# A change to a kernel

A Trainium2 kernel in raw Bass. Each change is traced through the code before it is run; then its result is given, and at the end why.

## The inputs

From the reference program:

~~~python
D_MODEL = 2048
BATCH = 1
SEQ = 256
DEPTH = 2
HEAD_DIM = 64
BLOCK = 128
WINDOW = 128
A_HEADS = D_MODEL // HEAD_DIM
A_KV_HEADS = 4
A_GROUP = A_HEADS // A_KV_HEADS
A_Q_DIM = A_HEADS * HEAD_DIM
A_KV_DIM = A_KV_HEADS * HEAD_DIM
B_HEADS = D_MODEL // HEAD_DIM
B_DIM = B_HEADS * HEAD_DIM
REL_BUCKETS = 32
REL_MAX_DIST = 128
D_FF = 5632
CONV_WIDTH = 3
LN_EPS = 1e-5
ALPHA = (2 * DEPTH) ** 0.25
BETA = (8 * DEPTH) ** -0.25
SCALE = HEAD_DIM ** -0.5
N_A_LAYERS = (DEPTH + 1) // 2
N_B_LAYERS = DEPTH // 2
kernel_name = 'hybrid_swa_sink_fox_convffn_deepnorm'
_drawn_inputs = setup_inputs
def setup_inputs(seed: int = 0) -> dict:
    key = jax.random.key(seed)
    ks = jax.random.split(key, 20)
    nrm = jax.random.normal
    f32 = jnp.float32
    x = nrm(ks[0], (BATCH, SEQ, D_MODEL), f32)
    din = D_MODEL ** -0.5
    a_w_qkv = jnp.concatenate([
        nrm(ks[1], (N_A_LAYERS, D_MODEL, A_Q_DIM), f32) * din,
        nrm(ks[2], (N_A_LAYERS, D_MODEL, A_KV_DIM), f32) * din,
        nrm(ks[3], (N_A_LAYERS, D_MODEL, A_KV_DIM), f32) * (din * BETA)], axis=-1)
    a_w_o = nrm(ks[4], (N_A_LAYERS, A_Q_DIM, D_MODEL), f32) * (A_Q_DIM ** -0.5 * BETA)
    a_sinks = nrm(ks[5], (N_A_LAYERS, A_HEADS), f32) * 0.5
    rel_bias = nrm(ks[6], (REL_BUCKETS, A_HEADS), f32) * 0.5
    b_w_qkvf = jnp.concatenate([
        nrm(ks[7], (N_B_LAYERS, D_MODEL, B_DIM), f32) * din,
        nrm(ks[8], (N_B_LAYERS, D_MODEL, B_DIM), f32) * din,
        nrm(ks[9], (N_B_LAYERS, D_MODEL, B_DIM), f32) * (din * BETA),
        nrm(ks[10], (N_B_LAYERS, D_MODEL, B_HEADS), f32) * (din * 0.5)], axis=-1)
    b_f_bias = 3.0 + 0.5 * nrm(ks[11], (N_B_LAYERS, B_HEADS), f32)
    b_w_o = nrm(ks[12], (N_B_LAYERS, B_DIM, D_MODEL), f32) * (B_DIM ** -0.5 * BETA)
    ffn_w_up = nrm(ks[13], (DEPTH, D_MODEL, 2 * D_FF), f32) * (din * BETA)
    ffn_conv_w = nrm(ks[14], (DEPTH, CONV_WIDTH, 2 * D_FF), f32) * (CONV_WIDTH ** -0.5)
    ffn_conv_b = nrm(ks[15], (DEPTH, 2 * D_FF), f32) * 0.02
    ffn_w_down = nrm(ks[16], (DEPTH, D_FF, D_MODEL), f32) * (D_FF ** -0.5 * BETA)
    ln_g = 1.0 + 0.02 * nrm(ks[17], (DEPTH, 2, D_MODEL), f32)
    ln_b = 0.02 * nrm(ks[18], (DEPTH, 2, D_MODEL), f32)
    return {'x': x, 'a_w_qkv': a_w_qkv, 'a_w_o': a_w_o, 'a_sinks': a_sinks, 'rel_bias': rel_bias,
            'b_w_qkvf': b_w_qkvf, 'b_f_bias': b_f_bias, 'b_w_o': b_w_o,
            'ffn_w_up': ffn_w_up, 'ffn_conv_w': ffn_conv_w, 'ffn_conv_b': ffn_conv_b,
            'ffn_w_down': ffn_w_down, 'ln_g': ln_g, 'ln_b': ln_b}
def setup_inputs(seed=0):
    import zlib
    import numpy as np
    out = dict(_drawn_inputs(seed))
    spreads = {}
    factors = {'a_sinks': 30.76, 'rel_bias': 3.714, 'b_f_bias': 34.2, 'ffn_conv_b': 8.0}
    for name, (base, spread) in spreads.items():
        noise = np.random.default_rng([zlib.crc32(name.encode()), seed]).standard_normal(out[name].shape)
        drawn = base * np.exp(spread * noise) if base else spread * noise
        out[name] = __import__('jax').numpy.asarray(drawn.astype(out[name].dtype))
    for name, factor in factors.items():
        out[name] = (out[name] * factor).astype(out[name].dtype)
    return out
~~~

## The kernel

This version passes the check below. Parts that the changes do not touch are left out, as marked.

~~~python
import math
from contextlib import ExitStack
import concourse.bass as bass
from concourse import mybir
FP32 = mybir.dt.float32
F32R = mybir.dt.float32r
ALU = mybir.AluOpType
ACT = mybir.ActivationFunctionType
P = 128
D = 2048
SEQ = 256
MT = SEQ // P
# ... lines 13 to 15 left out
HD = 64
HEADS = D // HD
# ... lines 18 to 22 left out
KT = D // P
FT = D_FF // P
HG = 8
GROUPS = HEADS // HG
UP_PAIRS = D_FF // COLS
OUT_GROUPS = D // COLS
RING = 4
AHEAD = 3
LOW_AHEAD = 2
HALVED = 3
X_PIECES = [slice(0, 2 * P), slice(2 * P, COLS)] + [slice(i * COLS, (i + 1) * COLS) for i in range(1, D // COLS)]
ALPHA = (2 * DEPTH) ** 0.25
SCALE = HD ** -0.5
LN_EPS = 1e-5
DVE_FULL = (0, 1, 2, 4, 6)
# ... lines 38 to 46 stand in the diff
CH_A_Q = CH_A_KV + KC
CH_O = [CH_A_Q + GROUPS * KC]
CH_UP = [CH_O[0] + OUT_GROUPS * KC]
CH_DOWN = [CH_UP[0] + 2 * UP_PAIRS * KC]
CH_B = CH_DOWN[0] + OUT_GROUPS * FC
CH_O.append(CH_B + 3 * GROUPS * KC)
CH_UP.append(CH_O[1] + OUT_GROUPS * KC)
CH_DOWN.append(CH_UP[1] + 2 * UP_PAIRS * KC)
CH_END = CH_DOWN[1] + OUT_GROUPS * FC
TURN_A_KV = 0
TURN_A_Q = (2, 0)
TURN_O = [tuple(t + GROUPS // 2 for t in TURN_A_Q)]
TURN_UP = [tuple(t + 2 for t in TURN_O[0])]
TURN_DOWN = [tuple(t + UP_PAIRS for t in TURN_UP[0])]
TURN_B = tuple(t + 2 for t in TURN_DOWN[0])
TURN_O.append((TURN_B[0] + 2 * GROUPS, TURN_B[1] + GROUPS))
TURN_UP.append(tuple(t + 2 for t in TURN_O[1]))
TURN_DOWN.append(tuple(t + UP_PAIRS for t in TURN_UP[1]))
LATE = KT - KT // GROUPS
OUT_DONE = 2 * KT - KT // GROUPS
# ... lines 67 to 72 left out
class Links:
    def __init__(self, eng, sem):
        self.eng, self.sem, self.base, self.n = eng, sem, 0, 0
    def link(self, ins):
        ins.then_inc(self.sem, 1)
        self.n += 1
        self.eng.wait_ge(self.sem, self.base + self.n)
    def enter(self, i, per):
        self.start, self.per = self.n + (self.base if isinstance(self.base, int) else 0), per
        self.base, self.n = i * per + self.start, 0
    def leave(self, turns):
        assert self.n == self.per, (self.n, self.per)
        self.base, self.n = self.start + turns * self.per, 0
def trunk(nc, x, a_w_qkv, a_w_o, a_sinks, rel_bias, b_w_qkvf, b_f_bias, b_w_o,
          ffn_w_up, ffn_conv_w, ffn_conv_b, ffn_w_down, ln_g, ln_b, out):
    ctx = ExitStack()
    with ctx:
        def sb(name, shape, dt=FP32, where=ctx):
            return where.enter_context(nc.sbuf_tensor(name, shape, dt))
        def sem(name):
            return ctx.enter_context(nc.semaphore(name))
        ident = sb("ident", [P, P])
# ... lines 95 to 97 left out
        mv = sb("mv", [P, MT, 2])
        eps = sb("eps", [P, 1])
        sd = sb("sd", [P, MT])
        rstd = sb("rstd", [P, 3, MT])
        mark = sb("mark", [P, HG])
        nmr = sb("nmr", [P, MT])
        warm = sb("warm", [P, 1])
        sb("fill_to_res", [P, (1920 - 1784) // 4])
        res = sb("res", [P, MT, D])
        raw = sb("raw", [P, RING, 2, COLS])
        w_hi = sb("w_hi", [P, RING, 2, COLS], F32R)
        w_lo = sb("w_lo", [P, RING, 2, COLS], F32R)
        with ExitStack() as first:
            tok = sb("tok", [P, MT, COLS], FP32, first)
        with ExitStack() as later:
# ... lines 113 to 119 stand in the diff
        lnp = sb("lnp", [P, 2, COLS])
        convcol = sb("convcol", [P, DEPTH, 4, 2 * FT])
        sb("fill_to_xh", [P, 320])
        with ExitStack() as first:
            xh_all = sb("xh", [P, PLACED], F32R, first)
        with ExitStack() as later:
            gain = sb("gain", [P, D], FP32, later)
            rows = sb("rows", [P, D], FP32, later)
        xh_hold = sb("xh_hold", [P, PLACED])
        with ExitStack() as first:
            xl_all = sb("xl", [P, PLACED], F32R, first)
        with ExitStack() as later:
            rows_hi = sb("rows_hi", [P, D], F32R, later)
            rows_lo = sb("rows_lo", [P, D], F32R, later)
        xl_hold = sb("xl_hold", [P, PLACED])
        with ExitStack() as mix:
            oh = sb("oh", [P, KT, SEQ], F32R, mix)
            ol = sb("ol", [P, KT, SEQ], F32R, mix)
            bias = sb("bias", [P, HG, SPAN], FP32, mix)
            qT = sb("qT", [P, 4, SEQ], FP32, mix)
            kT = sb("kT", [P, 4, SEQ], FP32, mix)
# ... lines 141 to 147 stand in the diff
            den = sb("den", [P, 2, MT * 4], FP32, mix)
            rden = sb("rden", [P, 2, MT * 4], FP32, mix)
            sinks = sb("sinks", [P, 2, HEADS], FP32, mix)
            relT = sb("relT", [BUCKETS, HEADS], FP32, mix)
            reld = sb("reld", [HEADS, SPAN], FP32, mix)
            wf = sb("wf", [P, KT, HEADS], FP32, mix)
            wf2 = sb("wf2", [P, KT, 2, HEADS], F32R, mix)
            fbc = sb("fbc", [HEADS, 1], FP32, mix)
            fs = [sb(f"fs{i}", [HEADS, SEQ], FP32, mix) for i in range(9)]
            cumq = sb("cumq", [P, MT, HEADS], FP32, mix)
        hid_h = sb("hid_h", [P, FT, SEQ], F32R)
        hid_l = sb("hid_l", [P, FT, SEQ], F32R)
        xhs, xls = ([t[:, at:at + KT * SEQ].rearrange("p (k t) -> p k t", t=SEQ) for at in PLACES] for t in (xh_all, xl_all))
        ps = ctx.enter_context(nc.psum_tensor("ps", [P, 8, COLS], FP32))
        S_BANK, O_BANK, PT_BANK, X_BANK = 4, 6, 7, 4
# ... lines 163 to 184 left out
        ident_ready = sem("ident_ready")
        par_turned = sem("par_turned")
        par_ready = sem("par_ready")
        xt_turned = sem("xt_turned")
        xt_full = sem("xt_full")
        first_turned = sem("first_turned")
        again_turned = sem("again_turned")
        first_full = sem("first_full")
        first_high = sem("first_high")
        first_low = sem("first_low")
        xt_high = sem("xt_high")
        xt_low = sem("xt_low")
        scores_ready = sem("scores_ready")
        scores_used = sem("scores_used")
        probs_ready = sem("probs_ready")
# ... lines 200 to 210 stand in the diff
        bias_ready = sem("bias_ready")
        sinks_ready = sem("sinks_ready")
        esinks_ready = sem("esinks_ready")
        conv_started = sem("conv_started")
        silu_done = sem("silu_done")
        prod_ready = sem("prod_ready")
        hid_high = sem("hid_high")
        hid_low = sem("hid_low")
        cw_ready = sem("cw_ready")
        eps_ready = sem("eps_ready")
        var_ready = sem("var_ready")
        sd_ready = sem("sd_ready")
        norm_ready = sem("norm_ready")
        z0_ready = sem("z0_ready")
        z1_ready = sem("z1_ready")
# ... lines 226 to 248 left out
        dve_own = sem("dve_own")
# ... lines 250 to 256 left out
        half_rows = [slice(0, HD), slice(HD, P)]
        def score_bank(j, idle):
            return (S_BANK, S_BANK + 1, 2 * idle, 2 * idle + 1)[j % 4]
        def turned_bank(j):
            return (PT_BANK, S_BANK, S_BANK + 1, O_BANK)[j % 4]
        def backwards(src):
            return src.rearrange("p (b t) -> p b t", t=P)[:, :, ::-1]
# ... lines 264 to 269 left out
        def _(sp):
# ... lines 271 to 287 left out
            with sp.Fori(0, GROUPS) as n:
                load_group(wa, n * COLS, n * (KC // 4) + CH_A_Q // 4, 0, KC)
            for l in range(DEPTH):
                if l == 1:
                    with sp.Fori(0, GROUPS) as n:
# ... lines 293 to 295 left out
                for loc, (i, k) in enumerate(WOVEN_OUT[::2]):
# ... lines 297 to 314 left out
        def _(gp):
            own = Links(gp, gp_own)
            own.link(gp.memset(ident[:, :], 0.0))
            gp.affine_select(out=ident[:, :], in_=ident[:, :], compare_op=ALU.not_equal, fill=1.0, base=0,
# ... lines 319 to 321 left out
            gp.dma_start(sinks[:, 0, :], a_sinks[0:1, :].to_broadcast([P, HEADS])).then_inc(gp_in, 16)
# ... lines 323 to 330 left out
            for i, src in enumerate((ln_g, ln_b)):
                gp.dma_start(cu[64 * i:64 * i + 64, 0, 0:P], src.rearrange("l s (k p) -> (l s k) p", p=P)).then_inc(par_in, 16)
            own.link(gp.memset(reld[:, :], MASKED))
            gp.wait_ge(gp_in, 32)
            gp.tensor_scalar(sinks[:, 1, :], sinks[:, 0, :], -1.0, None, ALU.mult).then_inc(sinks_ready, 1)
            for b in range(BUCKETS):
                ds_ = [d for d in range(P) if bucket(d) == b]
                lo, n = 2 * P - 1 - ds_[-1], len(ds_)
                last = gp.tensor_copy(reld[:, lo:lo + n], relT[:, b:b + 1].to_broadcast([HEADS, n]))
            own.link(last)
            gp.dma_start(rel_dram, reld[:, :]).then_inc(rel_out, 16)
            gp.wait_ge(rel_out, 16)
            for n in range(GROUPS):
                if n:
                    gp.wait_ge(scores_used, n * HG)
                off = n * (HG * SPAN)
                for lo, hi, at in ((P, SPAN, 0), (0, P, P)):
                    gp.dma_start(bias[:, :, lo:hi], bass.AP(rel_dram.tensor, off + at, [[1, P], [SPAN, HG], [1, hi - lo]])).then_inc(gp_in, 16)
                gp.wait_ge(gp_in, n * 32 + 64)
                gp.sem_inc(bias_ready, 1)
            gp_loads = 32 + 32 * GROUPS
            def scale_piece(l, s, count, i, loads):
                row_g, row_b = ln_g[l, s:s + 1, :], ln_b[l, s:s + 1, :]
                cols = slice(i * COLS, (i + 1) * COLS)
                gp.dma_start(lnp[:, 0, :], row_g[:, cols].to_broadcast([P, COLS])).then_inc(gp_in, 16)
                gp.dma_start(lnp[:, 1, :], row_b[:, cols].to_broadcast([P, COLS])).then_inc(gp_in, 16)
                gp.wait_ge(xt_low, KC * (count + 2))
                gp.wait_ge(gp_in, loads)
                for m in range(MT):
                    last = gp.tensor_tensor(res[:, m, cols], res[:, m, cols], lnp[:, 0, :], ALU.mult)
                own.link(last)
# ... lines 362 to 392 left out
            for n in range(GROUPS):
                gp.wait_ge(scores_used, n * HG + GROUPS * HG)
                off = n * (HG * SEQ)
                gp.dma_start(bias[:, :, P:SPAN], bass.AP(cum_dram.tensor, off, [[0, P], [SEQ, HG], [1, 2 * P]])).then_inc(gp_in, 16)
                gp.dma_start(bias[:, :, 0:P], bass.AP(cum_dram.tensor, off, [[0, P], [SEQ, HG], [1, P]])).then_inc(gp_in, 16)
                gp.wait_ge(gp_in, n * 64 + (gp_loads + 32))
                def add_query(a, m):
                    return gp.tensor_tensor(bias[:, :, a:a + P], bias[:, :, a:a + P],
                                            cumq[:, m, bass.ds(n * HG, HG)].unsqueeze(2).to_broadcast([P, HG, P]), ALU.add)
                add_query(P, 1)
                for a in (0, 2 * P):
                    last = gp.affine_select(out=bias[:, :, a:a + P], in_=bias[:, :, a:a + P], compare_op=ALU.is_ge,
                                            fill=MASKED, base=0, pattern=[[0, HG], [-1, P]], channel_multiplier=1)
                own.link(last)
                add_query(0, 0)
                own.link(add_query(2 * P, 1))
                gp.sem_inc(bias_ready, 1)
                scale_piece(0, 1, 1, n, n * 64 + (gp_loads + 64))
            gp_loads += 64 * GROUPS
# ... lines 412 to 414 left out
            gp.dma_start(gain[:, :], ln_g[1, 1:2, :].to_broadcast([P, D])).then_inc(full_in, 16)
            gp.memset(coef[:, :, :], 0.0)
            own.link(gp.memset(rows[:, :], 0.0))
            for row, src in ((0, ln_g), (32, ln_g), (96, ln_b)):
                gp.dma_start(rows[row:row + 1, :], src[1, 1:2, :]).then_inc(rows_in, 16)
            gp.memset(coef[:, :, 96:97], 1.0).then_inc(coef_ready, 1)
        @block.scalar
        def _(act):
            own = Links(act, act_own)
            def load_table(func):
                own.link(act.activation(warm[:, :], ident[:, 0:1], func))
# ... lines 426 to 429 left out
            load_table(ACT.Copy)
            def split_half(c, a):
# ... lines 432 to 435 left out
                act.activation(w_hi[:, c, a], raw[:, c, a], ACT.Copy).then_inc(high_ready if a else half_high, 1)
            def split(b4, loc):
# ... lines 438 to 446 left out
                act.activation(w_hi[:, loc % RING], raw[:, loc % RING], ACT.Copy).then_inc(high_ready, 1)
# ... lines 448 to 465 left out
            def xt_evacuate(xi, l, s, g):
                xh = xhs[xi]
                if xi == 0:
                    act.wait_ge(xt_turned, g + 1)
                    src = ps[:, X_BANK + g % 4, :].rearrange("p (a t) -> p a t", a=2)
                else:
# ... lines 472 to 479 left out
                    src = cg[:, 2 * (g % 2):2 * (g % 2) + 2, :]
                    if g in DVE_FULL:
                        act.wait_ge(xt_full, FULLS * (xi - 1) + DVE_FULL.index(g) + 1)
                    else:
# ... lines 484 to 489 left out
                        own.link(last)
                act.activation(xh[:, 2 * g:2 * g + 2, :], src, ACT.Copy).then_inc(xt_high, 1)
            def q_copy(s):
                act.activation(qT[:, 0:2, :].rearrange("p a (m t) -> p (a m) t", t=P), backwards(bank(s, 0)), ACT.Copy, scale=SCALE)\
                   .then_inc(acc_free[s][0], 1)
            def turned_copy(dst, s, scale=1.0):
                act.activation(dst[:, 0:2, :], bank(s, 0).rearrange("p (a t) -> p a t", a=2), ACT.Copy, scale=scale)\
                   .then_inc(acc_free[s][0], 1)
            def exponentials(s, hc):
                act.wait_ge(scores_used, hc + s + 1)
                q, j = s // 4, s % 4
                act.activation(prob[:, s % 4, 0:P], prob[:, s % 4, 0:P], ACT.Exp, scale=-1.0, bias=nmax[:, 0, s:s + 1],
                               accum_out=rsum[:, q, 0, j:j + 1])
                act.activation(prob[:, s % 4, P:SPAN], prob[:, s % 4, P:SPAN], ACT.Exp, scale=-1.0, bias=nmax[:, 1, s:s + 1],
                               accum_out=rsum[:, q, 1, j:j + 1]).then_inc(probs_ready, 1)
            def sink_exponentials(q, hc):
                act.wait_ge(sinks_ready, 1)
                for j in range(4):
# ... lines 508 to 521 stand in the diff
                for q in range(2):
                    at = SCORES_AT[q]
                    if k == at + 1:
                        exponentials(4 * q, hc)
                    if k == at + 2:
                        exponentials(4 * q + 1, hc)
                        exponentials(4 * q + 2, hc)
                    if k == at + 3:
# ... lines 530 to 543 stand in the diff
            def normalise(i):
                cols = slice(i * 2 * P, (i + 1) * 2 * P)
                act.activation(res[:, 0, cols], res[:, 0, cols], ACT.Identity, scale=rstd[:, 2, 0:1],
                               bias=nmr[:, 0:1]).then_inc(z0_ready, 1)
            def norm_and_first(xi, l, s):
                layer_norm(xi)
                act.wait_ge(norm_ready, xi)
                for i in range(2):
                    normalise(i)
                xt_evacuate(xi, l, s, 0)
                for i in range(2, 6):
                    normalise(i)
                xt_evacuate(xi, l, s, 1)
                for i in range(6, KC):
                    normalise(i)
            def mixer_a():
# ... lines 560 to 562 left out
                for k in slots(CH_A_Q // 4, 0):
                    if k == 0:
                        act.wait_ge(chunks_used, CH_A_Q)
                        act.activation(vv[:, 0, 0:KV_HEADS * HD], bank(0, 0)[:, KV_HEADS * HD:], ACT.Copy)
                        both = tok[:, 0, :].rearrange("p (h c d) -> p h c d", c=2, d=HD)
                        for c in range(2):
                            last = act.activation(both[:, :, c, :], bank(0, 0)[:, 0:KV_HEADS * HD].rearrange("p (h d) -> p h d", d=HD), ACT.Copy)
# ... lines 570 to 573 left out
                def turn(n, b4, nk=KT):
                    act.wait_ge(chunks_used, CH_A_Q + n * KC)
                    q_copy(n % 2)
                    for k in slots(b4, 0, nk):
                        attention_slot(k, (n - 1) * HG, (n - 1) * 2, (n - 1) * 4, True)
                for n in range(1, GROUPS):
                    turn(n, (CH_A_Q + n * KC) // 4)
                turn(GROUPS, CH_O[0] // 4, 2 * KT)
            def mixer_b():
                def turn(n, b4, first=False, nk=KT):
                    if not first:
                        load_table(ACT.Exp)
                        act.wait_ge(pv_done, n * HG + (GROUPS - 1) * HG)
                        act.wait_ge(chunks_used, n * (3 * KC) + CH_B)
                        act.activation(vv[:, 1, :], bank(0, 1), ACT.Copy).then_inc(acc_free[0][1], 1)
                    for k in slots(b4, 0, nk):
                        if first:
                            if k % 2 == 0 and k // 2 + 2 < KC:
                                xt_evacuate(2, 0, 1, k // 2 + 2)
                            if k == 13:
                                act.wait_ge(wf_in, 32)
                                act.activation(wf2[:, :, 0, :], wf[:, :, :], ACT.Copy).then_inc(wf_high, 1)
                            continue
                        attention_slot(k, (n + (GROUPS - 1)) * HG, (n + (GROUPS - 1)) * 2, (n - 1) * 4, False)
# ... lines 598 to 613 left out
                with act.Fori(0, GROUPS - 1) as i:
                    own.enter(i, 1)
                    turn(i + 1, i * (3 * KC // 4) + (CH_B + 3 * KC) // 4)
                    own.leave(GROUPS - 1)
                turn(GROUPS, CH_O[1] // 4, nk=2 * KT)
# ... lines 619 to 626 left out
            def up_finish(k, l, n):
                if k in (1, 3):
                    conv(cu, 1, l, n, k - 1, hid_low, n + l * UP_PAIRS)
                if k == 9:
                    act.wait_ge(prod_ready, n + (l * UP_PAIRS + 1))
                    act.activation(hid_h[:, bass.ds(n * 4, 4), :], cu[:, :, :], ACT.Copy).then_inc(hid_high, 1)
            def mlp(l):
# ... lines 634 to 659 left out
                for i in range(2):
                    cols = slice(i * D // 2, (i + 1) * D // 2)
                    act.activation(rows_hi[:, cols], rows[:, cols], ACT.Copy).then_inc(rows_high, 1)
# ... lines 663 to 665 left out
            act.activation(xhs[0][:, 0, :], ps[:, FIRST_BANK, 0:SEQ], ACT.Copy).then_inc(x0_high, 1)
            split_half(0, 0)
            act.wait_ge(xt_turned, 1)
            act.activation(xhs[0][:, 1, :], ps[:, X_BANK, SEQ:2 * SEQ], ACT.Copy).then_inc(xt_high, 1)
# ... lines 670 to 689 left out
            act.activation(coefT[:, :], ps[:, X_BANK, 0:SEQ], ACT.Copy).then_inc(coefT_ready, 1)
# ... lines 691 to 696 left out
        def _(dve):
            own = Links(dve, dve_own)
# ... lines 699 to 735 left out
            def xt_evacuate(xi, l, s, g):
                xh, xl = xhs[xi], xls[xi]
                if xi == 0:
                    src = ps[:, X_BANK + g % 4, :].rearrange("p (a t) -> p a t", a=2)
# ... lines 740 to 748 left out
                else:
                    src = cg[:, 2 * (g % 2):2 * (g % 2) + 2, :]
                high = xh[:, 2 * g:2 * g + 2, :].bitcast(FP32)
                dve.wait_ge(xt_high, KC * xi + g + 1)
                dve.tensor_tensor(xl[:, 2 * g:2 * g + 2, :], src, high, ALU.subtract).then_inc(xt_low, 1)
            def full_tile(l, s, k, b):
                return dve.tensor_scalar(cg[:, k % 4, :], ps[:, b, (k % 2) * SEQ:(k % 2 + 1) * SEQ],
                                         lncol[:, 0, l, s, k:k + 1], lncol[:, 1, l, s, k:k + 1], ALU.mult, ALU.add)
# ... lines 757 to 777 left out
            def q_copy(s):
                dve.tensor_scalar(qT[:, 2:4, :].rearrange("p a (m t) -> p (a m) t", t=P), backwards(bank(s, 1)), SCALE, None, ALU.mult)\
                   .then_inc(acc_free[s][1], 1)
            def turned_copy(dst, s, scale=None):
                src = bank(s, 1).rearrange("p (a t) -> p a t", a=2)
                if scale is None:
                    dve.tensor_copy(dst[:, 2:4, :], src).then_inc(acc_free[s][1], 1)
                else:
                    dve.tensor_scalar(dst[:, 2:4, :], src, scale, None, ALU.mult).then_inc(acc_free[s][1], 1)
            def reduce_scores(s, hc, group, sink, idle):
                if s == 0:
                    dve.wait_ge(bias_ready, group + 1)
                    if sink:
# ... lines 791 to 795 left out
                src = ps[:, score_bank(s, idle), :]
                for m, (lo, hi) in enumerate(((0, P), (P, SPAN))):
                    last = dve.tensor_tensor_reduce(out=prob[:, s % 4, lo:hi], in0=src[:, lo:hi], in1=bias[:, s, lo:hi],
                                                    scale=-1.0, scalar=sinks[:, 1, hc + s:hc + s + 1] if sink else -MASKED,
                                                    op0=ALU.add, op1=ALU.min, accum_out=nmax[:, m, s:s + 1])
                last.then_inc(scores_used, 1)
            def copy_probs(j, hc):
                dve.wait_ge(probsT_turned, hc + (j + 1))
                if j >= 4:
                    dve.wait_ge(pv_done, hc + 4)
                dve.tensor_copy(probT[:, j % 4, :], ps[:, turned_bank(j), 0:SPAN]).then_inc(probsT_ready, 1)
            def one_over_sums(q, hc, sink):
                dve.wait_ge(probs_ready, hc + 4 * (q + 1))
                if sink:
                    dve.wait_ge(esinks_ready, hc // 4 + q + 1)
                d = rsum[:, q].rearrange("p m j -> p (m j)")
# ... lines 812 to 831 stand in the diff
            def attention_slot(k, hc, quads, kt, group, sink, idle):
                for q in range(2):
                    at = SCORES_AT[q]
                    if k == at:
                        reduce_scores(4 * q, hc, group, sink, idle)
                        reduce_scores(4 * q + 1, hc, group, sink, idle)
                    if k == at + 1:
# ... lines 839 to 858 stand in the diff
            def residual(s, turn, used, n, pieces, tile0=0):
                if pieces:
                    dve.wait_ge(res_ready, pieces)
                cols = bass.ds(n * COLS, COLS)
                for m in range(MT):
                    if tile0:
                        dve.wait_ge(last_left if m else last_tile0, tile0)
                    else:
                        dve.wait_ge(chunks_used, used)
                    dve.scalar_tensor_tensor(res[:, m, cols], res[:, m, cols], ALPHA, bank(s, m), ALU.mult, ALU.add)\
                       .then_inc(acc_free[s][m], 1)
                    dve.wait_ge(acc_free[s][m], turn + 1)
                    if m == 0:
                        last = dve.bn_stats(stats[:, 0, bass.ds(n, 1), :].rearrange("p a b -> p (a b)"), res[:, 0, cols])
                        if tile0:
                            own.link(last)
                            last = dve.bn_aggr(mv[:, 0, :], stats[:, 0, 0:OUT_GROUPS, :].rearrange("p a b -> p (a b)"))
                    for half in range(2 if m == 1 else 0):
# ... lines 877 to 882 left out
                        if half == 0:
                            own.link(last)
# ... lines 885 to 895 left out
            def layer_norm(xi, last):
                own.link(last)
                dve.bn_aggr(mv[:, 1, :], stats[:, 1, :, :].rearrange("p a b -> p (a b)")).then_inc(var_ready, 1)
                dve.wait_ge(sd_ready, xi)
                own.link(dve.reciprocal(rstd[:, 0, :], sd[:, :]))
                own.link(dve.scalar_tensor_tensor(rstd[:, 1, :], rstd[:, 0, :], -0.5, rstd[:, 0, :], ALU.mult, ALU.mult))
                own.link(dve.scalar_tensor_tensor(rstd[:, 1, :], mv[:, :, 1], LN_EPS, rstd[:, 1, :], ALU.add, ALU.mult))
                own.link(dve.scalar_tensor_tensor(rstd[:, 2, :], rstd[:, 1, :], 1.5, rstd[:, 0, :], ALU.add, ALU.mult))
                dve.scalar_tensor_tensor(nmr[:, :], mv[:, :, 0], -1.0, rstd[:, 2, :], ALU.mult, ALU.mult).then_inc(norm_ready, 1)
                dve.wait_ge(norm_ready, xi)
            def normalise(i):
                cols = slice(i * 2 * P, (i + 1) * 2 * P)
                dve.tensor_scalar(res[:, 1, cols], res[:, 1, cols], rstd[:, 2, 1:2], nmr[:, 1:2], ALU.mult, ALU.add)\
# ... lines 909 to 921 left out
            def mixer_a():
# ... lines 923 to 925 left out
                for k in slots(CH_A_Q // 4, 0):
                    if k == 0:
                        dve.wait_ge(chunks_used, CH_A_Q)
                        dve.tensor_copy(vv[:, 1, 0:KV_HEADS * HD], bank(0, 1)[:, KV_HEADS * HD:])
                        both = tok[:, 1, :].rearrange("p (h c d) -> p h c d", c=2, d=HD)
                        for c in range(2):
                            last = dve.tensor_copy(both[:, :, c, :], bank(0, 1)[:, 0:KV_HEADS * HD].rearrange("p (h d) -> p h d", d=HD))
# ... lines 933 to 942 left out
                def turn(n, b4, nk=KT):
                    dve.wait_ge(chunks_used, CH_A_Q + n * KC)
                    q_copy(n % 2)
                    for k in slots(b4, 0, nk):
                        attention_slot(k, (n - 1) * HG, (n - 1) * 2, (n - 1) * 4, n - 1, True, n % 2)
                        if k == OUT_DONE:
                            out_residual(0, 0)
                for n in range(1, GROUPS):
                    turn(n, (CH_A_Q + n * KC) // 4)
                turn(GROUPS, CH_O[0] // 4, 2 * KT)
            def decay(k):
                z, nabs, e, u, lnu, d, zero, cum, ncum = fs
                if k == 3:
                    dve.wait_ge(fz_done, 1)
                    dve.wait_ge(wf_in, 32)
                    own.link(dve.tensor_scalar(z[:, :], ps[0:HEADS, 6, 0:SEQ], fbc[:, 0:1], None, ALU.add))
                    own.link(dve.tensor_tensor(z[:, :], z[:, :], ps[HEADS:2 * HEADS, 6, 0:SEQ], ALU.add))
                    dve.scalar_tensor_tensor(nabs[:, :], z[:, :], -1.0, z[:, :], ALU.mult, ALU.min).then_inc(decay_abs, 1)
                if k == 5:
# ... lines 962 to 964 left out
                    own.link(dve.tensor_scalar(d[:, :], u[:, :], -1.0, None, ALU.add))
                    own.link(dve.tensor_scalar(zero[:, :], d[:, :], 0.0, None, ALU.is_equal))
                    own.link(dve.tensor_tensor(d[:, :], d[:, :], zero[:, :], ALU.add))
                if k == 7:
                    own.link(dve.reciprocal(d[:, :], d[:, :]))
                    own.link(dve.tensor_tensor(d[:, :], d[:, :], e[:, :], ALU.mult))
                if k == 9:
                    dve.wait_ge(decay_ln, 1)
                    own.link(dve.tensor_tensor(lnu[:, :], lnu[:, :], zero[:, :], ALU.add))
                    own.link(dve.tensor_tensor(d[:, :], lnu[:, :], d[:, :], ALU.mult))
                    own.link(dve.scalar_tensor_tensor(z[:, :], z[:, :], 0.0, d[:, :], ALU.min, ALU.subtract))
                if k == 11:
                    own.link(dve.memset(zero[:, :], 1.0))
                    own.link(dve.tensor_tensor_scan(cum[:, :], zero[:, :], z[:, :], 0.0, ALU.mult, ALU.add))
                    dve.tensor_scalar(ncum[:, :], cum[:, :], -1.0, None, ALU.mult).then_inc(cum_ready, 1)
            def mixer_b():
                def turn(n, b4, first=False, nk=KT):
                    if not first:
                        dve.wait_ge(pv_done, n * HG + (GROUPS - 1) * HG)
                        dve.wait_ge(v_tile0, n)
                        dve.tensor_copy(vv[:, 0, :], bank(0, 0)).then_inc(acc_free[0][0], 1)
                    for k in slots(b4, 0, nk, after_norm=first):
# ... lines 987 to 992 left out
                        attention_slot(k, (n + (GROUPS - 1)) * HG, (n + (GROUPS - 1)) * 2, (n - 1) * 4, n + (GROUPS - 1), False,
                                       0 if nk > KT else 1)
                        if k == OUT_DONE:
                            out_residual(1, 0)
                    if nk > KT:
                        return
                    dve.wait_ge(chunks_used, n * (3 * KC) + (CH_B + KC))
                    turned_copy(qT, 0, SCALE)
                    for k in slots(b4, KC):
                        if first:
                            decay(k)
                    dve.wait_ge(chunks_used, n * (3 * KC) + (CH_B + 2 * KC))
                    turned_copy(kT, 1)
                    for k in slots(b4, 2 * KC):
                        if first and k == 3:
                            dve.wait_ge(cum_turned, 1)
                            dve.tensor_copy(cumq[:, :, :], ps[:, 7, 0:MT * HEADS].rearrange("p (m h) -> p m h", m=MT)).then_inc(cumq_ready, 1)
                turn(0, CH_B // 4, first=True)
                with dve.Fori(0, GROUPS - 1) as i:
                    turn(i + 1, i * (3 * KC // 4) + (CH_B + 3 * KC) // 4)
                turn(GROUPS, CH_O[1] // 4, nk=2 * KT)
            def conv(dst, h, l, n, j0):
                dve.wait_ge(conv_started, n * 8 + (l * 8 * UP_PAIRS + 4 * h + j0 + 2))
                for tap in (1, 0):
                    for j in (j0, j0 + 1):
                        lag = 2 - tap
                        src = ps[:, 2 * h + j // 2, (j % 2) * SEQ:(j % 2 + 1) * SEQ - lag]
                        last = dve.scalar_tensor_tensor(dst[:, j, lag:SEQ], src, cw[:, h, tap, j:j + 1], dst[:, j, lag:SEQ],
                                                        ALU.mult, ALU.add)
                        if tap == 0 and j0 == 2:
                            last.then_inc(acc_free[h][j - 2], 1)
                    if tap == 1:
                        own.link(last)
            def up_finish(k, l, n):
                if k in (3, 5):
                    conv(cu, 1, l, n, k - 3)
                if k == 7:
                    wait_free(dve, 1, n + (TURN_UP[l][1] + 1))
                    dve.wait_ge(silu_done, n + (l * UP_PAIRS + 1))
                    dve.tensor_tensor(cu[:, :, :], cu[:, :, :], cg[:, :, :], ALU.mult).then_inc(prod_ready, 1)
# ... lines 1033 to 1036 left out
            def gains(n):
                dve.wait_ge(full_in, 16)
                cols = slice(n * COLS, (n + 1) * COLS)
                for m in range(MT):
                    last = dve.tensor_tensor(res[:, m, cols], res[:, m, cols], gain[:, cols], ALU.mult)
                return last
            def mlp(l):
# ... lines 1044 to 1053 left out
                with dve.Fori(0, UP_PAIRS - 1) as i:
                    own.enter(i, 4)
                    turn(i + 1, i * (2 * KC // 4) + (CH_UP[l] + 2 * KC) // 4)
                    own.leave(UP_PAIRS - 1)
# ... lines 1058 to 1062 left out
                for n in range(1, OUT_GROUPS):
                    last = residual((n - 1) % 2, (t0, t1)[(n - 1) % 2] + (n - 1) // 2, CH_DOWN[l] + n * FC, n - 1, pieces)
                    if l == DEPTH - 1:
                        own.link(last)
# ... lines 1067 to 1098 left out
            own.link(dve.tensor_copy(coef[:, :, 0].bitcast(F32R), nmr[:, :]))
            dve.tensor_tensor(coef[:, :, 32].bitcast(F32R), nmr[:, :], coef[:, :, 0], ALU.subtract).then_inc(coef_ready, 1)
            own.link(gains(OUT_GROUPS - 1))
            for i in range(OUT_GROUPS):
                cols = slice(i * COLS, (i + 1) * COLS)
                for m in range(MT):
                    t = MT * i + m
                    dve.wait_ge(shift_ready, t + 1)
                    dve.scalar_tensor_tensor(res[:, m, cols], res[:, m, cols], rstd[:, 2, m:m + 1], ps[:, shift_bank(t), :],
                                             ALU.mult, ALU.add).then_inc(fin_ready, 1)
        @block.tensor
        def _(pe):
# ... lines 1111 to 1200 left out
            def keep_clock(us, b=X_BANK + 3):
                for _ in range(round(us / 0.427)):
                    pe.matmul(ps[:, b, 0:2 * P], ident[:, :], ident[:, :].unsqueeze(1).to_broadcast([P, 2, P]),
# ... lines 1204 to 1207 left out
            def xt_turn(xi, g):
# ... lines 1209 to 1213 left out
                for a in range(2):
# ... lines 1215 to 1218 left out
                    for m in range(MT):
                        last = pe.transpose(ps[:, b, a * SEQ + m * P:a * SEQ + (m + 1) * P],
                                            res[:, m, k * P:(k + 1) * P], ident[:, :])
                    if xi and k == 0:
                        last.then_inc(first_turned, 1)
                        for m in range(MT):
                            last = pe.transpose(ps[:, AGAIN_BANK, m * P:(m + 1) * P], res[:, m, 0:P], ident[:, :])
# ... lines 1226 to 1283 left out
            def turn_tok(s, turn, source_free, source_turns):
                wait_free(pe, source_free, source_turns)
                wait_free(pe, s, turn)
                for j in range(4):
                    for m in range(MT):
                        last = pe.transpose(ps[:, 2 * s + j // 2, (j % 2) * SEQ + m * P:(j % 2) * SEQ + (m + 1) * P],
                                            tok[:, m, j * P:(j + 1) * P], ident[:, :])
                last.then_inc(tok_turned, 1)
            def scores(q, hc, quads, kv, first_waits, idle):
                if q == 0:
                    first_waits()
                    pe.wait_ge(oT_low, quads)
                else:
                    pe.wait_ge(scores_used, hc + 4)
                    pe.wait_ge(probsT_ready, hc + 4)
                for i in (2 * q, 2 * q + 1):
                    kt = i if kv is None else kv
                    for lo, hi, qs, ks in ((0, P, slice(0, P), slice(0, P)), (P, SPAN, slice(P, SEQ), slice(0, SEQ))):
                        for c in range(2):
                            last = pe.matmul(ps[:, score_bank(2 * i + c, idle), lo:hi], qT[half_rows[c], i, qs], kT[half_rows[c], kt, ks],
                                             start=True, stop=True)
# ... lines 1305 to 1319 stand in the diff
                        j = 2 * i + c
                        cols = (j if kv is None else kv) * HD
# ... lines 1322 to 1334 stand in the diff
                        for j in range(4):
                            turn_probs(4 * q + j, hc, quads)
                    if k == SCORES_AT[q]:
                        scores(q, hc, quads, kv, first_waits, idle)
                if k == VALUES_AT[0]:
                    for i in (0, 1):
# ... lines 1341 to 1349 stand in the diff
                for slot, (i, k) in enumerate(WOVEN_OUT):
                    s = (i + 1) % 2
                    if slot == 0:
                        pe.wait_ge(oT_low, 2 * GROUPS * l + 2 * (GROUPS - 2))
                    if i == 0 and k in (LATE - 4, LATE - 2):
                        pe.wait_ge(oT_low, 2 * GROUPS * l + 2 * (GROUPS - 2) + (k - (LATE - 4)) // 2 + 1)
                    if i == 0 and k in (LATE, LATE + 2):
                        pe.wait_ge(oT_low, 2 * GROUPS * l + 2 * (GROUPS - 1) + (k - LATE) // 2 + 1)
                    if i == 1 and k == 0:
                        pe.wait_ge(scores_used, (l + 1) * HEADS)
                    if slot % 2 == 0:
                        pe.wait_ge(low_ready, CH_O[l] + slot // 2 + 1)
                    last = product(s, TURN_O[l][s], k, KT, oh, ol, (slot // 2) % RING)
                    if slot % 2 == 1:
                        last.then_inc(chunks_used, 1)
                    yield slot
            def mixer_a():
                first_group()
                for k in turned_group(1, TURN_A_Q[1], CH_A_Q // 4, 0):
                    if k == 1:
                        turn_tok(0, TURN_A_KV + 1, 0, TURN_A_KV + 1)
                    if k == 5:
                        pe.wait_ge(par_in, 96)
                        rows = cg[:, :, :].rearrange("p m (a b) -> p (m a) b", b=P)
                        pe.transpose(ps[:, X_BANK, 0:P], cu[:, 0, 0:P], ident[:, :]).then_inc(par_turned, 1)
                        for l in range(DEPTH):
                            for w in range(4):
                                last = pe.transpose(ps[:, X_BANK + 1 + l, w * 2 * FT:(w + 1) * 2 * FT],
                                                    rows[0:2 * FT, 4 * l + w, :], ident[0:2 * FT, 0:2 * FT])
                            last.then_inc(par_turned, 1)
                pe.wait_ge(par_ready, 5)
                def woven(k, n):
# ... lines 1382 to 1384 left out
                    attention_slot(k, (n - 1) * HG, (n - 1) * 2, n - 1, first_waits, n % 2)
                for n in range(1, GROUPS):
                    for k in turned_group((n + 1) % 2, TURN_A_Q[(n + 1) % 2] + n // 2, (CH_A_Q + n * KC) // 4, 0):
                        woven(k, n)
                for k in out_pair(0):
                    woven(k, GROUPS)
            def mixer_b():
# ... lines 1392 to 1394 left out
                def woven(k, n, n_idle=1):
# ... lines 1396 to 1398 left out
                    attention_slot(k, (n + (GROUPS - 1)) * HG, (n + (GROUPS - 1)) * 2, None, first_waits, n_idle)
                def turn(n, b4, first=False):
# ... lines 1401 to 1417 left out
                    for k in group(0, n * 2 + (t0 + 1), b4, 2 * KC, xh, xl, tile0=v_tile0):
                        if first and k == 2:
                            pe.wait_ge(cum_ready, 1)
                            for m in range(MT):
                                last = pe.transpose(ps[:, 7, m * HEADS:(m + 1) * HEADS], fs[7][:, m * P:(m + 1) * P],
                                                    ident[0:HEADS, 0:HEADS])
                            last.then_inc(cum_turned, 1)
                turn(0, CH_B // 4, first=True)
                with pe.Fori(0, GROUPS - 1) as i:
                    turn(i + 1, i * (3 * KC // 4) + (CH_B + 3 * KC) // 4)
                for k in out_pair(1):
                    woven(k, GROUPS, 0)
# ... lines 1430 to 1466 left out
            for m in range(MT):
                last = pe.transpose(ps[:, X_BANK, m * P:(m + 1) * P], coef[:, m, :], ident[:, :])
# ... lines 1469 to 1481 left out
def kernel(**inputs):
# ... lines 1483 to 1492 left out
    for i, (shape, dtype) in enumerate(_OUTS):
# ... lines 1494 to 1499 left out
~~~

## The check

Each version is built for the chip and then run in the instruction-level simulator with its race detector on. The run must end, and the outputs must be finite and agree with the reference within bounds. A version can fail by a data race, a semaphore race, a deadlock, NaN or inf, wrong values, a read of memory that it has not written, or a refusal by the build. The simulator fills memory that was never written with NaN and refuses most reads of bytes that still belong to an earlier tile.

## Change 1, to the kernel above

~~~diff
--- before.py
+++ after.py
@@ -38,9 +38,9 @@
 FULLS = len(DVE_FULL)
 MASKED = -3.0e38
 SPAN = 3 * P
-SCORES_AT = (1, 7)
-TURNED_AT = (5, 11)
-VALUES_AT = (7, 13)
+SCORES_AT = (1, 8)
+TURNED_AT = (6, 13)
+VALUES_AT = (8, 15)
 KC = KT // 2
 FC = FT // 2
 CH_A_KV = 0
@@ -113,7 +113,7 @@
             coef = sb("coef", [P, MT, P], FP32, later)
             coefT = sb("coefT", [P, SEQ], F32R, later)
         with ExitStack() as between:
-            rden_by_row = sb("rden_by_row", [P, 2, MT * 4 * HD], FP32, between)
+            diag = sb("diag", [P, MT * 4, P], FP32, between)
         tok_hold = sb("tok_hold", [P, MT * COLS])
         cg = sb("cg", [P, 4, SEQ])
         cu = sb("cu", [P, 4, SEQ])
@@ -141,7 +141,6 @@
             vv = sb("vv", [P, MT, COLS], FP32, mix)
             prob = sb("prob", [P, 4, SPAN], FP32, mix)
             probT = sb("probT", [P, 4, SPAN], FP32, mix)
-            oT = sb("oT", [P, 2, 2, SEQ], FP32, mix)
             nmax = sb("nmax", [P, MT, HG], FP32, mix)
             rsum = sb("rsum", [P, 2, MT, 4], FP32, mix)
             esink = sb("esink", [P, 2, MT, 4], FP32, mix)
@@ -200,11 +199,7 @@
         probsT_turned = sem("probsT_turned")
         probsT_ready = sem("probsT_ready")
         pv_done = sem("pv_done")
-        o_ready = sem("o_ready")
-        rden_ready = sem("rden_ready")
-        rden_spread = sem("rden_spread")
-        oT_turned = sem("oT_turned")
-        oT_ready = sem("oT_ready")
+        diag_ready = sem("diag_ready")
         oT_high = sem("oT_high")
         oT_low = sem("oT_low")
         rel_out = sem("rel_out")
@@ -508,14 +503,9 @@
                     s = 4 * q + j
                     ins = act.activation(esink[:, q, :, j], nmax[:, :, s], ACT.Exp, bias=sinks[:, 0, hc + s:hc + s + 1])
                 ins.then_inc(esinks_ready, 1)
-            def spread_sums(q, quads):
-                act.wait_ge(rden_ready, quads + (q + 1))
-                act.wait_ge(oT_turned, quads)
-                act.activation(rden_by_row[:, q, :].rearrange("p (j d) -> p j d", d=HD),
-                               rden[:, q, :].unsqueeze(2).to_broadcast([P, MT * 4, HD]), ACT.Copy).then_inc(rden_spread, 1)
-            def out_high(q, quads, kt, reverse):
-                act.wait_ge(oT_ready, quads + (q + 1))
-                src = oT[:, q].rearrange("p a t -> p (a t)")
+            def out_high(q, hc, kt, reverse):
+                act.wait_ge(pv_done, hc + 4 * (q + 1))
+                src = ps[:, O_BANK, :]
                 act.activation(oh[:, bass.ds(kt + 2 * q, 2), :].rearrange("p a (m t) -> p (a m) t", t=P),
                                backwards(src) if reverse else src.rearrange("p (a t) -> p a t", t=P), ACT.Copy).then_inc(oT_high, 1)
             def attention_slot(k, hc, quads, kt, sink):
@@ -530,14 +520,10 @@
                         exponentials(4 * q + 3, hc)
                         if sink:
                             sink_exponentials(q, hc)
-                if k == 10:
-                    spread_sums(0, quads)
-                if k == 12:
-                    spread_sums(1, quads)
-                if k == 13:
-                    out_high(0, quads, kt, sink)
+                if k == 9:
+                    out_high(0, hc, kt, sink)
                 if k == 15:
-                    out_high(1, quads, kt, sink)
+                    out_high(1, hc, kt, sink)
             def layer_norm(xi):
                 act.wait_ge(var_ready, xi)
                 act.activation(sd[:, :], mv[:, :, 1], ACT.Sqrt, bias=eps[:, :]).then_inc(sd_ready, 1)
@@ -812,20 +798,13 @@
                 if sink:
                     own.link(dve.tensor_tensor(den[:, q, :], d, esink[:, q].rearrange("p m j -> p (m j)"), ALU.add))
                     d = den[:, q, :]
-                dve.reciprocal(rden[:, q, :], d).then_inc(rden_ready, 1)
-            def out_copy(q, hc, quads):
-                dve.wait_ge(oT_low, quads)
-                dve.wait_ge(pv_done, hc + 4 * (q + 1))
-                dve.tensor_copy(oT[:, q], ps[:, O_BANK, :].rearrange("p (a t) -> p a t", t=SEQ)).then_inc(o_ready, 1)
-            def out_norm(q, quads):
-                dve.wait_ge(oT_turned, quads + (q + 1))
-                dve.wait_ge(o_ready, quads + (q + 1))
-                dve.tensor_tensor(oT[:, q], ps[:, S_BANK + q, :].rearrange("p (a t) -> p a t", t=SEQ), oT[:, q],
-                                  ALU.mult).then_inc(oT_ready, 1)
+                own.link(dve.reciprocal(rden[:, q, :], d))
+                dve.tensor_tensor(diag[:, :, :], ident[:, :].unsqueeze(1).to_broadcast([P, MT * 4, P]),
+                                  rden[:, q, :].unsqueeze(2).to_broadcast([P, MT * 4, P]), ALU.mult).then_inc(diag_ready, 1)
             def out_low(q, quads, kt, reverse):
                 dve.wait_ge(oT_high, quads + (q + 1))
                 at = bass.ds(kt + 2 * q, 2)
-                src = oT[:, q].rearrange("p a t -> p (a t)")
+                src = ps[:, O_BANK, :]
                 dve.tensor_tensor(ol[:, at, :].rearrange("p a (m t) -> p (a m) t", t=P),
                                   backwards(src) if reverse else src.rearrange("p (a t) -> p a t", t=P),
                                   oh[:, at, :].bitcast(FP32).rearrange("p a (m t) -> p (a m) t", t=P), ALU.subtract).then_inc(oT_low, 1)
@@ -839,20 +818,13 @@
                         reduce_scores(4 * q + 2, hc, group, sink, idle)
                     if k == at + 2:
                         reduce_scores(4 * q + 3, hc, group, sink, idle)
-                if k == 9:
-                    one_over_sums(0, hc, sink)
-                    out_copy(0, hc, quads)
-                if k == 11:
-                    one_over_sums(1, hc, sink)
                 for q in range(2):
+                    if k == SCORES_AT[q] + 4:
+                        one_over_sums(q, hc, sink)
                     if k in (TURNED_AT[q], TURNED_AT[q] + 1):
                         for c in range(2):
                             copy_probs(4 * q + 2 * (k - TURNED_AT[q]) + c, hc)
-                if k == 13:
-                    out_norm(0, quads)
-                if k == 14:
-                    out_copy(1, hc, quads)
-                    out_norm(1, quads)
+                if k == 11:
                     out_low(0, quads, kt, sink)
                 if k == 15:
                     out_low(1, quads, kt, sink)
@@ -1305,15 +1277,17 @@
                     last.then_inc(scores_ready, 2)
             def turn_probs(j, hc, quads):
                 pe.wait_ge(probs_ready, hc + (j + 1))
+                pe.wait_ge(diag_ready, quads + j // 4 + 1)
                 if turned_bank(j) == O_BANK:
-                    pe.wait_ge(o_ready, quads + j // 4)
-                for b in range(3):
-                    last = pe.transpose(ps[:, turned_bank(j), b * P:(b + 1) * P], prob[:, j % 4, b * P:(b + 1) * P], ident[:, :])
+                    pe.wait_ge(oT_low, quads + j // 4)
+                for b, m in enumerate((0, 1, 1)):
+                    last = pe.matmul(ps[:, turned_bank(j), b * P:(b + 1) * P], prob[:, j % 4, b * P:(b + 1) * P],
+                                     diag[:, m * 4 + j % 4, :], start=True, stop=True)
                 last.then_inc(probsT_turned, 1)
             def times_values(i, hc, quads, kv):
                 if i % 2 == 0:
-                    pe.wait_ge(o_ready, quads + i // 2)
-                pe.wait_ge(probsT_ready, hc + 2 * (i + 1))
+                    pe.wait_ge(oT_low, quads + i // 2)
+                pe.wait_ge(probsT_ready, hc + 4 * (i // 2 + 1))
                 at = i % 2 * SEQ
                 for m, lo, hi in ((0, 0, SEQ), (1, SEQ, SPAN)):
                     for c in range(2):
@@ -1322,13 +1296,6 @@
                         last = pe.matmul(ps[half_rows[c], O_BANK, at + m * P:at + SEQ], vv[:, m, cols:cols + HD],
                                          probT[:, j % 4, lo:hi], start=(m == 0), stop=(m == 1), skip_group_check=True)
                 last.then_inc(pv_done, 2)
-            def turn_sums(q, quads):
-                pe.wait_ge(rden_spread, quads + (q + 1))
-                for a in range(2):
-                    for m in range(MT):
-                        last = pe.transpose(ps[:, S_BANK + q, a * SEQ + m * P:a * SEQ + (m + 1) * P],
-                                            rden_by_row[:, q, (2 * m + a) * P:(2 * m + a + 1) * P], ident[:, :])
-                last.then_inc(oT_turned, 1)
             def attention_slot(k, hc, quads, kv, first_waits, idle):
                 for q in range(2):
                     if k == TURNED_AT[q]:
@@ -1341,9 +1308,6 @@
                         times_values(i, hc, quads, kv)
                 if k == VALUES_AT[1]:
                     pe.wait_ge(scores_used, hc + HG)
-                    pe.wait_ge(probsT_ready, hc + HG)
-                    turn_sums(0, quads)
-                    turn_sums(1, quads)
                     for i in (2, 3):
                         times_values(i, hc, quads, kv)
             def out_pair(l):
~~~

### Trace

1. The diff, hunk by hunk.
 - Slot constants: SCORES_AT[1] goes 7 to 8, TURNED_AT (5,11) to (6,13), VALUES_AT (7,13) to (8,15).
 - SBUF: `rden_by_row` becomes `diag` [P,8,128] in the `between` stack; `oT` leaves the `mix` stack.
 - Semaphores: `o_ready`, `rden_ready`, `rden_spread`, `oT_turned` and `oT_ready` go; `diag_ready` comes.
 - Scalar: `spread_sums` goes; `out_high` reads PSUM bank 6 at k=9 and k=15 after `pv_done`.
 - Vector: `one_over_sums` gains `own.link` on the reciprocal and a multiply that fills `diag`; `out_copy` and `out_norm` go; `out_low` reads bank 6 at k=11 and k=15.
 - Tensor: `turn_probs` becomes a matmul against `diag`; waits move to `oT_low`; `turn_sums` goes.

2. Space and placement. `rden_by_row` held 2·512·4 = 4096 bytes per partition and `diag` holds 8·128·4 = 4096. `tok` is 2·512·4 = 4096 at the same place, so `tok_hold` still covers it. The `mix` stack shrinks by 4096. `tok` is last read by `turn_tok` at k=1 of the first turned group; the first `diag` write is in `turn(1)` at k=5, behind `dve.wait_ge(chunks_used, CH_A_Q + n * KC)`, which comes from products that the tensor queue issues after those transposes, and matmuls complete in program order. That closes the overlap at the front. The line that holds back the later `coef` memset stands in omitted code.

3. Values. Is `diag` indexed as it is filled? `rden[:, q, :]` is ordered `(m j)`, since `d` is `rsum[:, q].rearrange("p m j -> p (m j)")`. The reader uses `diag[:, m * 4 + j % 4, :]` with m = 0, 1, 1 for the blocks [0,P), [P,2P), [2P,3P). The sums were taken over [0,P) for m=0 and [P,SPAN) for m=1. A matmul gives prob.T @ diag, which is the transpose with each query's column scaled by its reciprocal. The values agree, and the operands are fp32 SBUF with a PSUM output.

4. Single `diag` buffer. Quad 0 is filled at k=5 and read by four `turn_probs` at k=6. Quad 1 overwrites it at k=12. By then the vector queue has passed `dve.wait_ge(probsT_turned, hc + (j + 1))` with j=3, at k=7. The next group's fill at k=5 follows j=7, passed at k=14. Write after read is ordered. The reader waits `diag_ready >= quads + j // 4 + 1`: for n=1, 1 and then 2; for the last mixer_a group (quads=6), 7 and 8. Two increments come per group, so the count agrees.

5. Bank 6. `turn_probs(3)` writes it behind `oT_low >= quads`, and `copy_probs(3)` empties it. `times_values(0)` now waits `hc + 4 * (i // 2 + 1)` = hc+4, so the copy is finished. Scalar reads after `pv_done >= hc+4`, vector after `oT_high >= quads+1`, and tensor returns through `oT_low >= quads+1` in `turn_probs(7)`. The three engines take turns there. Banks 4, 5 and 7 are released by `probsT_ready >= hc+4` before `scores(1)`, and by `diag_ready >= quads+2`, which implies all eight exponentials, before the second turns.

6. Can the new schedule stall? Quad 0: exponentials through k=4, `one_over_sums` at 5, turns at 6, copies at 6 and 7, values at 8, `out_high` at 9, `out_low` at 11. Quad 1: scores at 8, exponentials at 9 to 11, `one_over_sums` at 12, turns at 13, copies at 13 and 14, values at 15, outputs at 15. `copy_probs(4)` needs `pv_done` hc+4, met at slot 8. In `out_pair`, slot 12 or later may wait `scores_used` for all heads, whose scores were issued at slot 8. `WOVEN_OUT` is left out, but `OUT_DONE` = 32−4 = 28 suggests that the late products come after slot 15. No cycle is visible.

7. The added link: `own.link(dve.reciprocal(rden[:, q, :], d))`, followed by a multiply that reads `rden[:, q, :]`. `Links.link` increments `n` at trace time and emits `wait_ge(self.sem, self.base + self.n)`. Does every caller fit that count? In mixer_a the calls come from `for n in range(1, GROUPS)`, a Python loop, and from the direct call `turn(GROUPS, ...)` after it, so each link has its own number.

8. In mixer_b the vector code is
 `with dve.Fori(0, GROUPS - 1) as i:` / `turn(i + 1, ...)`
 with no `own.enter` or `own.leave`, unlike the scalar engine's loop (`own.enter(i, 1)`) and the vector loop in `mlp` (`own.enter(i, 4)`). With `sink` False, `one_over_sums` formerly had no link there: its only link sat under `if sink:`. Within the looped `turn`, `decay` runs only under `first`. So the body now holds two links with constant wait values.

9. Run the loop with `dve_own` at N on entry. Trip 0: quad 0's reciprocal raises it to N+1 and the wait is for N+1; quad 1 raises it to N+2 and waits N+2. Both are exact. Trip 1: the reciprocal is issued with the semaphore already at N+2; the wait for N+1 passes at once. Quad 1's wait for N+2 passes too. Trip 2 starts at N+4 and is the same. The body leaves the semaphore at N+6 while Python's `n` has grown by 2. `turn(GROUPS)` then waits for N+3 and N+4, already passed, and later links such as `layer_norm(2)`'s chain wait four too low.

10. Does anything else order reciprocal and multiply in trip 1? They are neighbours on the vector queue with only that wait between them. The Trainium skill's VectorE page says that the drain does not make a same-engine read after write safe, and that a statistic read by the next op without a semaphore came out stale. `rden` is written and read with nothing ordering them.

11. Weighing. Placement, values, bank hand-offs and slot order hold in the printed lines. The fault is the uncounted link inside the mixer_b loop: from its second trip the multiply filling `diag` is unordered with the reciprocal writing `rden`, on every schedule. The increments all come in order from one engine, so the stale wait is better described as a missing order on data than as a semaphore race. Wrong values could follow, but the detector should meet the `rden` access first. The forecast is a data race.

Verdict before the run: it fails with a data race (chance of passing: 5 in 100).

### Result

The version failed with a data race.

~~~text
RaceCondition: Single-core race (core 0)
READ(rden) without proper synchronization with prior op WRITE(rden) which is DVE instruction #1042, but this READ is only synchronized with DVE instructions through #1040.
Prior Instruction I-4990 : DVE Reciprocal wait:S[probs_ready]>=R[DVE_tmp_4976] out=[dt.float32@rden_set:[[16, 128], [1, 8]]] in=[dt.float32@rsum_set:[[16, 128], [1, 8]]]  update:S[dve_own]++1
Current Instruction I-4992 : DVE TensorTensor wait:S[dve_own]>=93 out=[dt.float32@diag_set:[[1024, 128], [1, 1024]]] in=[dt.float32@ident_set:[[128, 128], [0, 8], [1, 128]], dt.float32@rden_set:[[16, 128], [1, 8], [0, 128]]] op=AluOpType.mult  update:S[diag_ready]++1
~~~

## Trying a fix

Steps 7 to 10 found it: the current `TensorTensor` reads `rden` behind a fixed `dve_own` >= 93, while `Reciprocal` #1042 is covered only through #1040. The vector `Fori` in `mixer_b` must count its two links per trip with `own.enter` and `own.leave`; no other printed loop lacks this.

~~~diff
--- before.py
+++ after.py
@@ -982,5 +982,7 @@
                 turn(0, CH_B // 4, first=True)
                 with dve.Fori(0, GROUPS - 1) as i:
+                    own.enter(i, 2)
                     turn(i + 1, i * (3 * KC // 4) + (CH_B + 3 * KC) // 4)
+                    own.leave(GROUPS - 1)
                 turn(GROUPS, CH_O[1] // 4, nk=2 * KT)
             def conv(dst, h, l, n, j0):
~~~

With `sink` False each trip makes two links, one per quad, so the waits become start + 2i + 1 and start + 2i + 2, and `leave` carries six increments onward. The `decay` links lie outside the loop. A hidden link in left-out lines would trip the assertion in `leave`, but none was counted before the change. A second risk is the `coef` memset over `diag`, whose guard is not printed. Both look less likely than a pass. Chance of passing: 86 in 100.

The patched version passed the check.

The run confirms the missing per-trip count as the fault and shows that the assertion in `leave` held; the patched version was not run on a chip. It cures the fault: each multiply waits for its own reciprocal, and every part of the change stays in place. The forecast's remarks on hidden links and on the `coef` guard were guesses at left-out lines. `enter` and `leave` were not tested apart.

## Why change 1 failed

A wait inside a hardware loop that stands for an increment made in the same trip must ask for a count that moves with the trip, where the semaphore keeps rising from trip to trip. The rule follows from `Links.link`, whose target is fixed when the code is traced unless `enter` makes the base depend on the loop variable. Before the change the reader of the reciprocals was the scalar engine, held by `act.wait_ge(rden_ready, quads + (q + 1))`, a count that moves with the group. Given the stale reads in step 10, a chip could be harmed too.

The trace in hindsight. Steps 8, 9 and 10 decided it.

One detail of step 9 is false: "later links such as `layer_norm(2)`'s chain". The first turn of mixer_b already runs `xt_evacuate(2, 0, 1, ...)`, so that norm precedes the loop. The next norm, with xi 3, is the first one after it. The counts N+6 against N+2, and four too low, recount correctly.

Those low waits after the loop are removed in the patched version by `own.leave`. Step 6's view of `WOVEN_OUT` and step 2's `coef` hold-back rested on left-out lines; the pass settles them for the simulator only. The assertion in `leave` confirms step 8's two links per trip.

To carry over. When a change adds a counted same-engine wait to a helper, check every hardware loop that calls the helper: where the semaphore keeps rising from trip to trip, the wait's target must advance by the increments of each trip, and after the loop the count must include the increments of all trips.
